# A change to a kernel

A Trainium2 kernel in raw Bass. Each change is traced through the code before it is run; then its result is given, and at the end why.

## The inputs

From the reference program:

~~~python
D_MODEL = 1024
BATCH = 1
SEQ = 256
DEPTH = 1
HEAD_DIM = 64
BRANCH_WIDTH = D_MODEL // 2
N_BRANCHES = 4
N_HEADS = BRANCH_WIDTH // HEAD_DIM
SSM_HEADS = N_HEADS
SSM_GROUPS = 2
SSM_STATE = 128
SSM_CONV = 4
SSM_CHUNK = 256
SSM_BC = SSM_GROUPS * SSM_STATE
SSM_CONV_DIM = BRANCH_WIDTH + 2 * SSM_BC
MOBA_BLOCK = 256
MOBA_TOPK = 3
MOBA_Q_CHUNK = 64
FOX_Q_BLOCK = 128
SWA_WINDOW = 128
SWA_KV_HEADS = 2
REL_BUCKETS = 32
REL_MAX_EXACT = REL_BUCKETS // 2
REL_MAX_DISTANCE = 1024
N_BIAS_HEADS = 2 * N_HEADS
D_FF = 256 * math.ceil(8 * D_MODEL / 3 / 256)
NORM_EPS = 1e-6
SPLIT_SIZES = (
    BRANCH_WIDTH,
    SSM_CONV_DIM,
    SSM_HEADS,
    3 * BRANCH_WIDTH,
    3 * BRANCH_WIDTH,
    N_HEADS,
    BRANCH_WIDTH,
    2 * SWA_KV_HEADS * HEAD_DIM,
    N_BRANCHES * D_MODEL,
)
D_IN_PROJ = sum(SPLIT_SIZES)
SPLIT_POINTS = [int(v) for v in np.cumsum(SPLIT_SIZES)[:-1]]
D_CONV = 1024
CONV_WIDTH = 31
RWKV_HEAD = 64
RWKV_HEADS = D_MODEL // RWKV_HEAD
def setup_inputs(seed=0):
    out = dict(first_inputs(seed))
    for name, value in second_inputs(seed + 1).items():
        if name != "x":
            out[name + "_2"] = value
    return out
def setup_inputs(seed=0):
    import zlib
    import numpy as np
    out = dict(_drawn_inputs(seed))
    spreads = {}
    factors = {'conv_b': 4.322,
     'sinks': 4.054,
     'ada_b_2': 8.0,
     'conv_b_2': 8.0,
     'conv_ln_g_2': 6.812,
     'conv_ln_b_2': 64.0,
     'rwkv_w2_2': 8.0,
     'rwkv_a0_2': 8.0,
     'rwkv_k_k_2': 18.558,
     'rwkv_k_a_2': 6.25,
     'rwkv_gn_g_2': 4.464,
     'rwkv_gn_b_2': 59.559}
    for name, (base, spread) in spreads.items():
        noise = np.random.default_rng([zlib.crc32(name.encode()), seed]).standard_normal(out[name].shape)
        drawn = base * np.exp(spread * noise) if base else spread * noise
        out[name] = jnp.asarray(drawn.astype(out[name].dtype))
    for name, factor in factors.items():
        out[name] = (out[name] * factor).astype(out[name].dtype)
    return out
~~~

## The kernel

This version passes the check below. Parts that the changes do not touch are left out, as marked.

~~~python
import math
from contextlib import ExitStack
import numpy as np
import concourse.bass as bass
from concourse import mybir
F32 = mybir.dt.float32
ACT = mybir.ActivationFunctionType
ALU = mybir.AluOpType
AX = mybir.AxisListType
T = 256
D = 1024
P = 128
KT = D // P
TT = T // P
W = 512
HD = 64
NH = W // HD
PAIRS = NH // 2
N_BR = 4
GROUPS = 2
D_FF = 2816
FF_TILES = D_FF // P
# ... lines 23 to 38 left out
def columns(*fields):
    at, out = 0, {}
# ... lines 41 to 44 left out
PCOL, NPCOL = columns(("norm_mix", KT), ("norm_ffn", KT), ("norm_final", KT), ("norm_g", KT),
# ... lines 46 to 49 left out
RCOL, NRCOL = columns(("dt_bias", NH), ("forget_bias", NH), ("a_log", NH), ("sinks", NH))
CCOL, NCCOL = columns(("ident", P), ("flip", P), ("upper", P), ("ones", P), ("upper2", P),
# ... lines 52 to 55 left out
NKEPT = CCOL["onehot"]
NFIRST = CCOL["off_first"]
# ... lines 58 to 97 left out
    def __init__(self, sem, by=1):
        self.sem, self.by, self.n, self.value = sem, by, 0, {}
    def step(self, name):
        self.n += self.by
        assert self.value.get(name, self.n) == self.n, name
        self.value[name] = self.n
        return self.sem, self.by
    def upto(self, name):
        return self.sem, self.value.get(name, 1)
class Dry:
# ... lines 108 to 110 left out
    scalar_tensor_tensor = tensor_reduce = tensor_tensor_reduce = reciprocal = memset = dma_start = nothing
    wait_ge = then_inc = nothing
def build(nc, a, out):
    with ExitStack() as ctx:
        def sb(name, *shape):
            return ctx.enter_context(nc.sbuf_tensor(name, list(shape), F32))
        def tally(name, by=1):
            return Tally(ctx.enter_context(nc.semaphore(name)), by)
        pe, act, dve, pool = (tally("steps_done_by_" + n) for n in ("pe", "act", "dve", "pool"))
# ... lines 120 to 128 stand in the diff
        to_out = tally("stores_to_out", 16)
        cst = sb("cst", P, NKEPT)
        par = sb("par", P, NPCOL)
        row = sb("row", P, NRCOL)
        bank = [ctx.enter_context(nc.psum_tensor(f"bank{n}", [P, 512], F32)) for n in range(8)]
        slots = sb("slots", P, N_SLOTS, D)
        slot = [slots[:, n, :] for n in range(N_SLOTS)]
        hT = sb("hT", P, KT, T)
        x = sb("x", P, TT, D)
# ... lines 138 to 144 stand in the diff
        padA = sb("padA", P, 30 + T)
        conv = sb("conv", P, T)
        th = sb("th", P, T)
        g_dram = nc.dram_tensor("g_scratch", [2 * NH, 3 * P], F32, kind="Internal")
        cum_dram = nc.dram_tensor("cum_scratch", [2 * NH, 3 * P], F32, kind="Internal")
        def C(name, n=P, rows=P, off=0):
            return cst[0:rows, CCOL[name] + off:CCOL[name] + off + n]
        def PC(name, j=0, n=1):
            return par[:, PCOL[name] + j:PCOL[name] + j + n]
        def view3(ap, n):
            return ap.rearrange("p (a b) -> p a b", b=n)
        def half(n):
            return bank[n][:, 0:T]
        ident, flip, ones = C("ident"), C("flip"), C("ones")
        cT = PC("c", 0, KT)
        pad1 = padA[:, 0:CONV1 - 1 + T]
        quarter = [(t, h) for t in range(TT) for h in range(2)]
        ARENA = 30800
        arena = sb("arena", P, ARENA)
        used = [0]
        def carve(*shape, rows=P):
            n = int(np.prod(shape))
            v = arena[0:rows, used[0]:used[0] + n]
            used[0] += n
            assert used[0] <= ARENA, used[0]
            if len(shape) == 2:
                v = v.rearrange("p (a b) -> p a b", a=shape[0])
            elif len(shape) == 3:
                v = v.rearrange("p (a b c) -> p a b c", a=shape[0], b=shape[1])
            return v
        xn = arena[:, 8 * T:8 * T + TT * D].rearrange("p (t d) -> p t d", t=TT)
# ... lines 176 to 186 left out
        cmask = carve(P)
# ... lines 188 to 192 left out
        cst1 = carve(NFIRST - NKEPT)
        cumT = carve(3 * P)
        wdv = carve(KT, P + 2 * NH)
# ... lines 196 to 205 left out
        acb = carve(2, T)
        cm = carve(2, 3 * P)
# ... lines 208 to 211 left out
        dec = [carve(3 * P) for _ in range(2)]
# ... lines 213 to 215 left out
        rsb = carve(T)
        mixT = carve(KT, T)
        tb = [carve(T) for _ in range(N_BR)]
# ... lines 219 to 229 stand in the diff
        rsc = carve(T)
        low_rank = carve(2 * KT, P)
# ... lines 232 to 238 stand in the diff
        XW = {n: carve(T) for n in "rkv"}
        kkr, kk, rn, t1, kp, aT, bT = (carve(T) for _ in range(7))
        lw, en, odd = (carve(T) for _ in range(3))
# ... lines 242 to 244 left out
        Af = [carve(T) for _ in range(2)]
        Rf = [carve(T) for _ in range(3)]
        Nt, Xs, Gs = (carve(CHUNKS, CHUNK) for _ in range(3))
# ... lines 248 to 266 left out
        S = {b: bank[2 + n] for n, b in enumerate("bcd")}
        O = {"b": bank[7][:, 0:T], "c": bank[7][:, T:], "d": bank[6][:, 0:T], "y": bank[6][:, T:]}
        TURN = {"b": bank[5], "c": bank[2], "d": bank[3]}
        NR = 9
        R_, K_, V_, VAL, GATE, OGP, ROG, GCP, GRP = range(NR)
        LAST = R_PAIRS - 1
        NEXT, OWN = (VAL, GATE, K_, R_, V_), (OGP, ROG, GCP, GRP)
# ... lines 274 to 277 left out
        def proj(w, q):
            return half(PLACE[w, q] % 2)
# ... lines 280 to 286 left out
        def cst2_of(name, n=CHUNK, off=0):
            at = CCOL[name] - NFIRST + off
# ... lines 289 to 298 left out
        def project(e, psum, w, rhs, kt=KT):
            for k in range(kt):
                end = e.matmul(psum, w[:, k * P:(k + 1) * P], rhs[:, k, :], start=k == 0, stop=k == kt - 1)
            return end
        def turn_tokens(e, b, src, k):
            for t in range(TT):
                end = e.transpose(bank[b][:, t * P:(t + 1) * P], src[:, t, k * P:(k + 1) * P], ident)
            return end
# ... lines 307 to 310 left out
        def pe_norm(e, tag):
            e.wait_ge(*dve.upto(f"{tag}.xn1"))
            for k in range(KT):
                if k >= 4:
                    e.wait_ge(*dve.upto(f"{tag}.h{k - 4}"))
                turn_tokens(e, k % 4, xn, k).then_inc(*pe.step(f"{tag}.turn{k}"))
# ... lines 317 to 469 left out
        def pe_mix(e):
            e.wait_ge(*dve.upto("ya.sq"))
            e.wait_ge(*act.upto(f"gate7.{PAIRS - 1}"))
            sum_channels(e, half(0), sqs, W // P).then_inc(*pe.step("ya.sum"))
            for m in range(KT):
                for b in (1, 2, 3, 0):
                    e.wait_ge(*in_slot[b].upto(f"wb{b}.{m}"))
                    if m == 0:
                        if b == 1:
                            e.wait_ge(*act.upto(f"yt.d.{PAIRS - 1}"))
                        if b == 0:
                            e.wait_ge(*dve.upto("ya.y3"))
# ... lines 482 to 540 stand in the diff
            return e.matmul(bank[4][:, T:2 * T], lo2[:, j, :], AL, start=True, stop=True)
        def decay_mm(e):
            for t in range(TT):
# ... lines 544 to 546 left out
        def products(e, out, lhs, rhs):
# ... lines 548 to 556 left out
        def projection(e, w, q):
            n = PLACE[w, q]
            e.wait_ge(*in_slot[w].upto(f"rw{w}.{q}"))
            if n > 1:
                before, pair = ORDER[n - 2]
                if before in (OGP, ROG):
                    e.wait_ge(*dve.upto(f"{'og' if before == OGP else 'rg'}.{pair}"))
                else:
                    name = {VAL: "hv", GATE: "cth", R_: "pad.r", K_: "pad.k", V_: "pad.v", GCP: "gc", GRP: "gr"}[before]
                    e.wait_ge(*act.upto(f"{name}.{pair}"))
            for k in range(KT):
                end = e.matmul(proj(w, q), slot[w][:, k * P:(k + 1) * P], hT[:, k, :], start=k == 0, stop=k == KT - 1)
                if k == KT - 1:
                    end.then_inc(*pe.step(f"p{w}.{q}"))
                yield
# ... lines 572 to 583 left out
        def early_output(e, m):
# ... lines 585 to 591 left out
            if m == 2:
                e.wait_ge(*dve.upto("ln.ms"))
            if m == 3:
                e.wait_ge(*act.upto(f"gc.{LAST}"))
                e.wait_ge(*act.upto(f"gr.{LAST}"))
            for k in range(KT - 2):
# ... lines 598 to 606 stand in the diff
            low_rank_mm(e, 0).then_inc(*pe.step("low.0"))
            for _ in projection(e, R_, 0):
                pass
            e.wait_ge(*in_cst2.upto("cst2"))
# ... lines 611 to 613 left out
            e.wait_ge(*dve.upto("kk.sq.0"))
            e.matmul(half(5), C("pair"), rn, start=True, stop=True).then_inc(*pe.step("kk.sum.0"))
# ... lines 616 to 905 left out
        def act_heads(e, i):
# ... lines 907 to 909 left out
            def exps(hh):
                for n, b in enumerate("bcd"):
                    for t in range(TT):
# ... lines 913 to 918 left out
                        e.activation(Lg[hh][:, n, cols], Lg[hh][:, n, cols], ACT.Exp, bias=mx[:, m:m + 1], scale=-1.0,
                                     accum_out=sm[:, m:m + 1]).then_inc(*act.step(f"e.{b}{hh}.{t}.{i}"))
            def turned(b, hh):
                e.wait_ge(*pe.upto(f"t.{b}{hh}.{i}"))
                if i:
                    e.wait_ge(*pe.upto(f"pv.y0d1.{i - 1}"))
                e.activation(PT[hh]["bcd".index(b)], TURN[b][:, 0:3 * P], ACT.Copy).then_inc(*act.step(f"pt.{b}{hh}.{i}"))
# ... lines 926 to 952 left out
            for n, (b, done) in enumerate((("b", "pv.c0b1"), ("c", "pv.c0b1"), ("d", "pv.y0d1"))):
                e.wait_ge(*pe.upto(f"{done}.{i}"))
                e.activation(YT[1 + n][:, i, :], O[b], ACT.Copy, scale=0.5).then_inc(*act.step(f"yt.{b}.{i}"))
            for j in range(4, 8):
                gate(j)
        def act_mix(e):
# ... lines 959 to 1001 stand in the diff
                e.wait_ge(*dve.upto(f"R.{j - 1}"))
            e.activation(lw, bank[4][:, 0:T], ACT.Tanh, scale=0.5).then_inc(*act.step(f"lw.tanh.{j}"))
            e.activation(aT, bank[4][:, T:2 * T], ACT.Tanh, bias=a0h[:, j:j + 1], scale=0.5).then_inc(*act.step(f"a.tanh.{j}"))
        def act_decays(e, j):
            e.wait_ge(*pe.upto(f"cw.{j}"))
            if j == 0:
                e.wait_ge(*pool.upto("ex.first"))
            e.activation(en, bank[4][:, 0:T], ACT.Exp, bias=mid[:, 0:1], scale=-1.0).then_inc(*act.step(f"en.{j}"))
# ... lines 1010 to 1029 left out
        def act_gate(e, q):
# ... lines 1031 to 1033 left out
            e.activation(cth, proj(GATE, q), ACT.Tanh, scale=0.5).then_inc(*act.step(f"cth.{q}"))
        def act_output(e, j):
            e.wait_ge(*pe.upto(f"O{CHUNKS - 1}.{j}"))
            if j:
                e.wait_ge(*dve.upto(f"YR.{j - 1}"))
            e.activation(Oc, half(6), ACT.Copy).then_inc(*act.step(f"Oc.{j}"))
# ... lines 1040 to 1046 stand in the diff
            act_decays(e, 0)
            act_kk(e, 0)
            act_pad(e, "v", V_, 0)
# ... lines 1050 to 1159 left out
        def dve_scales(e, tag, ms, eps):
            e.wait_ge(*ms)
            e.tensor_scalar(stat[:, 2:4], stat[:, 0:2], 1.0 / D, eps, ALU.mult, ALU.add).then_inc(*dve.step(f"{tag}.ms"))
            e.wait_ge(*act.upto(f"{tag}.sd"))
            e.reciprocal(stat[:, 4:6], stat[:, 2:4]).then_inc(*dve.step(f"{tag}.rs"))
            e.wait_ge(*dve.upto(f"{tag}.rs"))
        def dve_norm(e, tag, weight):
            dve_scales(e, tag, act.upto(f"{tag}.sq{TT - 1}"), 1e-6)
            for t in range(TT):
                e.tensor_scalar(xn[:, t, :], x[:, t, :], stat[:, 4 + t:5 + t], None, ALU.mult).then_inc(*dve.step(f"{tag}.xn{t}"))
            for k in range(KT):
                e.wait_ge(*pe.upto(f"{tag}.turn{k}"))
                e.tensor_scalar(hT[:, k, :], half(k % 4), PC(weight, k), None, ALU.mult).then_inc(*dve.step(f"{tag}.h{k}"))
# ... lines 1173 to 1236 left out
        def dve_heads(e, i):
# ... lines 1238 to 1247 left out
            def maxima(hh):
                for n, b in enumerate("bcd"):
# ... lines 1250 to 1255 left out
                    for t, (at, m) in enumerate(((0, P), (P, T))):
                        add = cm[:, hh, at:at + m] if b == "c" else Hk[:, r, T - m:T]
                        k = 6 * hh + 2 * n + t
                        e.tensor_tensor_reduce(out=Lg[hh][:, n, at + t:at + t + m], in0=S[b][:, at:at + m], in1=add, scale=1.0,
                                               scalar=nsink[:, 2 * i + hh:2 * i + hh + 1] if b == "d" else 3e38, op0=ALU.add, op1=ALU.min,
                                               accum_out=mx[:, k:k + 1]).then_inc(*dve.step(f"mx.{b}{hh}{t}.{i}"))
            def weights(hh):
# ... lines 1263 to 1266 left out
                for n, b in enumerate("bcd"):
                    for t in range(TT):
                        at, m = (0, P) if t == 0 else (P + 1, T)
# ... lines 1270 to 1272 left out
            def turned(hh):
                e.wait_ge(*pe.upto(f"t.c{hh}.{i}"))
                if i:
                    e.wait_ge(*pe.upto(f"pv.c0b1.{i - 1}"))
                e.tensor_copy(PT[hh][1], TURN["c"][:, 0:3 * P]).then_inc(*dve.step(f"pt.c{hh}.{i}"))
# ... lines 1278 to 1329 left out
        def dve_mix(e):
# ... lines 1331 to 1341 left out
            for k in range(W // P):
                e.scalar_tensor_tensor(out=YT[0][:, k, :], in0=YT[0][:, k, :], scalar=PC("ssm_norm", k), in1=rsb,
                                       op0=ALU.mult, op1=ALU.mult).then_inc(*dve.step(f"ya.y{k}"))
            for m in range(KT):
                for b in (1, 2, 3, 0):
                    e.wait_ge(*pe.upto(f"br{b}.{m}"))
                    if m and b == 1:
# ... lines 1349 to 1396 stand in the diff
            e.scalar_tensor_tensor(out=low, in0=low, scalar=PC("mu", 24), in1=padz[:, 1:],
                                   op0=ALU.mult, op1=ALU.add).then_inc(*dve.step("lora.s"))
            e.wait_ge(*dve.upto("lora.s"))
            e.wait_ge(*pool.upto("AL.zero"))
            e.tensor_copy(AL[HD:P, :], low[HD:P, :]).then_inc(*dve.step("AL"))
# ... lines 1402 to 1449 left out
        def taps(e, q, lo, hi):
            for n in range(lo, hi):
                w = par[:, PCOL["conv_k"] + q * CONV2 + n:PCOL["conv_k"] + q * CONV2 + n + 1]
                o, src = odd if n % 2 else CU[:, q, :], padA[:, n:n + T]
# ... lines 1454 to 1722 left out
        def pool_heads(e, i):
# ... lines 1724 to 1729 left out
            for hh in range(2):
# ... lines 1731 to 1735 left out
                e.tensor_copy(Lg[hh][:, 2, P:SROW:LOGIT], nsink[:, r:r + 1].to_broadcast([P, 2])).then_inc(*pool.step(f"sink{hh}.{i}"))
        def pool_mix(e, m):
            e.wait_ge(*dve.upto(f"br3.{m}"))
            e.tensor_tensor(tb[2], tb[2], tb[3], ALU.add).then_inc(*pool.step(f"mix23.{m}"))
            e.wait_ge(*dve.upto(f"br0.{m}"))
            e.tensor_tensor(tb[0], tb[0], tb[1], ALU.add).then_inc(*pool.step(f"mix01.{m}"))
# ... lines 1742 to 1750 stand in the diff
            e.memset(padA[:, :], 0.0).then_inc(*pool.step("pad2.zero"))
            for n in "krv":
                e.memset(pads[n], 0.0).then_inc(*pool.step(f"pad.{n}.zero"))
            e.memset(ex, math.exp(MID)).then_inc(*pool.step("ex.first"))
# ... lines 1755 to 1779 left out
        def load(e, n, src, name, rows=P, width=D):
            return e.dma_start(slot[n][0:rows, 0:width], src).then_inc(*in_slot[n].step(name))
# ... lines 1782 to 1839 left out
        def sp_mix(e):
            free = {0: f"qb.{PAIRS - 1}", 1: f"kb.{PAIRS - 1}", 2: f"vbc.{PAIRS - 1}", 3: f"vbc.{PAIRS - 1}"}
            for m in range(KT):
                for b in (1, 2, 3, 0):
                    e.wait_ge(*pe.upto(f"br{b}.{m - 1}" if m else free[b]))
                    load(e, b, a["w_br"][m * 4 + b, :, :], f"wb{b}.{m}", width=W)
# ... lines 1846 to 1881 stand in the diff
            for j in range(1, R_PAIRS):
                if j < LAST:
                    for w in NEXT:
                        load_projection(w, j + 1)
                for w in OWN:
                    load_projection(w, j)
# ... lines 1888 to 1915 left out
        def sync(e):
            sp_pre(e)
            for i in range(PAIRS):
                sp_heads(e, i)
            sp_mix(e)
            sp_ffn(e)
            sp_rwkv(e)
            sp_out(e)
# ... lines 1924 to 1930 stand in the diff
        def _(e):
            tensor(e)
        @block.scalar
        def _(e):
            scalar(e)
        @block.vector
        def _(e):
            vector(e)
        @block.gpsimd
        def _(e):
            gpsimd(e)
        @block.sync
        def _(e):
# ... lines 1944 to 1950 left out
def layouts(w):
    o = {"x": w["x"][0], "cst": shape_constants(), "rel_bias": w["rel_bias"]}
    par = np.zeros((P, NPCOL), np.float32)
# ... lines 1954 to 1972 left out
    both = lambda s: np.concatenate([wi[:, s:s + HD]] * 2, 1)
# ... lines 1974 to 1996 left out
    lo = np.concatenate([w["rwkv_w2_2"][0], w["rwkv_a2_2"][0]], 0)
# ... lines 1998 to 2012 left out
~~~

## The check

Each version is built for the chip and then run in the instruction-level simulator with its race detector on. The run must end, and the outputs must be finite and agree with the reference within bounds. A version can fail by a data race, a semaphore race, a deadlock, NaN or inf, wrong values, a read of memory that it has not written, or a refusal by the build. The simulator fills memory that was never written with NaN and refuses most reads of bytes that still belong to an earlier tile. The race detector takes semaphore waits and drains, with what follows from them, as order. Queue order serves between TensorE's matmuls and transposes, except in the row-tile case below; on another engine it does not order a compute instruction's write after an earlier compute instruction's read, whatever the distance. It also counts as data races, when nothing orders them, two engines on one PSUM bank and 32-partition quadrant, reads included; two matmuls from different row tiles of one tiling mode into one bank and quadrant; and two Pool instructions in which different Q7 cores both read or both write the same 16 partitions, the cores being counted from each operand's start partition. A wait on an engine's compute instruction covers its earlier compute instructions. Most reads of SBUF or PSUM bytes last written under another tensor's name are refused, padding included.

## Change 1, to the kernel above

~~~diff
--- before.py
+++ after.py
@@ -120,9 +120,9 @@
         N_SLOTS = 12
         in_slot = [tally(f"loads_into_slot{n}", 16) for n in range(N_SLOTS)]
         in_x = [tally(f"loads_into_x{t}", 16) for t in range(TT)]
-        in_ident, in_cst, in_par, in_row, in_relb, in_cst1, in_wdv, in_hk, in_cst2, in_lo2, in_cmask, in_acb, in_cm = (
+        in_ident, in_cst, in_par, in_row, in_relb, in_cst1, in_wdv, in_hk, in_cst2, in_lo2, in_cmask, in_acb, in_cm, in_g = (
             tally("loads_into_" + n, 16)
-            for n in ("ident", "cst", "par", "row", "relb", "cst1", "wdv", "hk", "cst2", "lo2", "cmask", "acb", "cm"))
+            for n in ("ident", "cst", "par", "row", "relb", "cst1", "wdv", "hk", "cst2", "lo2", "cmask", "acb", "cm", "g"))
         in_ada = [tally(f"loads_into_ada{n}", 16) for n in range(2)]
         to_g = tally("stores_to_g", 16)
         to_cum = tally("stores_to_cum", 16)
@@ -138,7 +138,8 @@
         x3T = x[:, :, :].rearrange("p t d -> p (t d)").rearrange("p (k n) -> p k n", n=T)
         adaA = sb("adaA", P, 3 * D)
         stat = sb("stat", P, 6)
-        small = sb("small", P, 56)
+        small = sb("small", P, 64)
+        sums = sb("sums", P, 24)
         warm = sb("warm", P, 1)
         relb = sb("relb", REL_BUCKETS, 2 * NH)
         sc = sb("sc", P, KT)
@@ -219,11 +220,26 @@
         FF_STEP = 2
         FF_TRIPS = FF_TILES // FF_STEP
         ud = [carve(T) for _ in range(FF_STEP)]
-        gu = [carve(T) for _ in range(FF_STEP)]
+        HELD = FF_TILES - 7
+        gu = [carve(T) for _ in range(FF_STEP + 5)]
         tg = [carve(T) for _ in range(FF_STEP)]
+        diag = [carve(P) for _ in range(4)]
+        gsq = arena[:, 24 * T:24 * T + D]
+        x2 = arena[:, 16 * T:16 * T + TT * D].rearrange("p (t d) -> p t d", t=TT)
         mod = small[:, 0:24]
         gs = small[:, 24:32]
         a0h, oka, kah = small[:, 32:40], small[:, 40:48], small[:, 48:56]
+        gsg = small[:, 56:64]
+        def tokens(t):
+            return slice(t * P, (t + 1) * P)
+        def columns_half(h):
+            return slice(h * 512, (h + 1) * 512)
+        def turned(b, k):
+            return bank[b + k // 4][:, k % 4 * P:(k % 4 + 1) * P]
+        def gu_tile(n):
+            return gu[n % 2 if n < 17 else n - 15]
+        def down_slot(n):
+            return (2, 5)[n % 2] if n < 17 else n - 11
         used[0] = 0
         YR, CU, OG, GC, GR = (carve(KT, T) for _ in range(5))
         TW, AL = carve(T), carve(T)
@@ -232,7 +248,6 @@
         lo2, lo2w = low_rank[:, 0:KT, :], low_rank[:, KT:, :]
         cst2 = carve(CCOL["cmask"] - NFIRST)
         padz = carve(1 + T)
-        xg = OG[:, :, :].rearrange("p k n -> p (k n)").rearrange("p (t d) -> p t d", t=TT)
         low = carve(T)
         block2_end = used[0]
         pads = {n: carve(1 + T) for n in ("r", "k", "v")}
@@ -482,59 +497,112 @@
                     else:
                         e.wait_ge(*dve.upto(f"br{b}.{m - 1}"))
                     project(e, half(b), slot[b][:, 0:W], YT[b], kt=W // P).then_inc(*pe.step(f"br{b}.{m}"))
-        def rows_times(e, w, lhs, start, stop):
-            for n, (t, h) in enumerate(quarter):
-                end = e.matmul(bank[4 + n][:, :], lhs[:, t * P:(t + 1) * P], w[:, h * 512:(h + 1) * 512],
-                               start=start, stop=stop)
+        def rows_times(e, t, w, lhs, start, stop):
+            for h in range(2):
+                end = e.matmul(bank[4 + 2 * t + h][:, :], lhs[:, tokens(t)], w[:, columns_half(h)], start=start, stop=stop)
+            return end
+        def turn_scaled(e, b, src, t, by):
+            for k in range(KT):
+                end = e.matmul(turned(b, k), src[:, t, k * P:(k + 1) * P], by, start=True, stop=True)
             return end
         def pe_w_out(e):
             for k in range(KT):
                 e.wait_ge(*in_slot[4 + k].upto(f"wo{k}"))
                 e.wait_ge(*pool.upto(f"mix.{k}"))
-                rows_times(e, slot[4 + k], mixT[:, k, :], k == 0, k == KT - 1).then_inc(*pe.step(f"out{k}"))
+                end = rows_times(e, 0, slot[4 + k], mixT[:, k, :], k == 0, k == KT - 1)
+            end.then_inc(*pe.step("out.first"))
+            for k in range(KT):
+                if k == 4:
+                    e.wait_ge(*dve.upto("norm2.diag0"))
+                    turn_scaled(e, 0, x, 0, diag[0]).then_inc(*pe.step("norm2.turn0"))
+                rows_times(e, 1, slot[4 + k], mixT[:, k, :], k == 0, k == KT - 1).then_inc(*pe.step(f"out{k}"))
+        def modulation(e, n):
+            if n == 0:
+                e.wait_ge(*dve.upto(f"ada5.{PAIRS - 1}"))
+            e.matmul(bank[2 * (n % 2)][:, T:2 * T], ones, adaA[:, n * T:(n + 1) * T], start=True, stop=True).then_inc(*pe.step(f"mod.mm{n}"))
+        def half_project(e, psum, w, t):
+            for k in range(KT):
+                end = e.matmul(psum[:, tokens(t)], w[:, k * P:(k + 1) * P], hT[:, k, tokens(t)], start=k == 0, stop=k == KT - 1)
+            return end
+        def pe_ffn_first(e):
+            e.wait_ge(*act.upto("norm2.h3.0"))
+            e.wait_ge(*dve.upto("norm2.h7.0"))
+            for f in range(FF_STEP):
+                for n, what in enumerate("gu"):
+                    e.wait_ge(*in_slot[3 * f + n].upto(f"w{what}{f}.0"))
+                    half_project(e, half(2 * f + n), slot[3 * f + n], 0)
+            e.wait_ge(*dve.upto("norm2.diag1"))
+            turn_scaled(e, 4, x, 1, diag[1]).then_inc(*pe.step("norm2.turn1"))
+            modulation(e, 0)
+            modulation(e, 1)
+            e.wait_ge(*act.upto("norm2.h3.1"))
+            e.wait_ge(*dve.upto("norm2.h7.1"))
+            for f in range(FF_STEP):
+                for n, what in enumerate("gu"):
+                    half_project(e, half(2 * f + n), slot[3 * f + n], 1).then_inc(*pe.step(f"{what}{f}.0"))
         def pe_ffn(e):
-            e.wait_ge(*dve.upto(f"ada5.{PAIRS - 1}"))
-            for j in range(24):
-                end = e.matmul(bank[3][:, T + j:T + j + 1], adaA[:, j * P:(j + 1) * P], ones[:, 0:1], start=True, stop=True)
-            end.then_inc(*pe.step("mod.mm"))
-            pe_norm(e, "norm2")
-            e.wait_ge(*dve.upto("x1.3"))
+            def down(t, n):
+                return rows_times(e, t, slot[down_slot(n)], gu_tile(n), n == 0, n == FF_TILES - 1)
+            pe_ffn_first(e)
             for i in range(FF_TRIPS):
+                if i:
+                    for f in range(FF_STEP):
+                        e.wait_ge(*dve.upto(f"tg2.{f}.{i - 1}"))
+                        n = 2 * i + f
+                        if n <= 13:
+                            e.wait_ge(*dve.upto(f"mod.x{n - 2}"))
+                        if n < 12:
+                            modulation(e, n)
+                        e.wait_ge(*in_slot[3 * f].upto(f"wg{f}.{i}"))
+                        project(e, half(2 * f), slot[3 * f], hT).then_inc(*pe.step(f"g{f}.{i}"))
+                        e.wait_ge(*in_slot[3 * f + 1].upto(f"wu{f}.{i}"))
+                        e.wait_ge(*act.upto(f"ud{f}.{i - 1}"))
+                        project(e, half(2 * f + 1), slot[3 * f + 1], hT).then_inc(*pe.step(f"u{f}.{i}"))
                 for f in range(FF_STEP):
-                    for n, what in enumerate("gu"):
-                        e.wait_ge(*in_slot[3 * f + n].upto(f"w{what}{f}.{i}"))
-                        if i == 0:
-                            e.wait_ge(*dve.upto("mod"))
-                        elif what == "g":
-                            e.wait_ge(*dve.upto(f"tg2.{f}.{i - 1}"))
-                        else:
-                            e.wait_ge(*act.upto(f"ud{f}.{i - 1}"))
-                        project(e, half(2 * f + n), slot[3 * f + n], hT).then_inc(*pe.step(f"{what}{f}.{i}"))
-                for f in range(FF_STEP):
-                    e.wait_ge(*in_slot[3 * f + 2].upto(f"wd{f}.{i}"))
+                    n = 2 * i + f
+                    e.wait_ge(*in_slot[down_slot(n)].upto(f"wd{n}"))
                     e.wait_ge(*dve.upto(f"gu{f}.{i}"))
-                    rows_times(e, slot[3 * f + 2], gu[f], i == 0 and f == 0, i == FF_TRIPS - 1 and f == FF_STEP - 1).then_inc(*pe.step(f"down{f}.{i}"))
+                    end = down(0, n)
+                    if n < HELD:
+                        down(1, n).then_inc(*pe.step(f"down{n}"))
+                    if n == FF_TILES - 2:
+                        down(1, HELD).then_inc(*pe.step(f"down{HELD}"))
+            end.then_inc(*pe.step("down.first"))
         def pe_norm34(e):
-            e.wait_ge(*in_slot[N_SLOTS - 2].upto("g_row"))
-            for h in range(2):
-                end = e.matmul(bank[h][:, :], ones[0:1, :], slot[N_SLOTS - 2][0:1, h * 512:(h + 1) * 512], start=True, stop=True)
-            end.then_inc(*pe.step("g_final"))
-            e.wait_ge(*dve.upto("norm3.x3"))
-            for k in range(KT):
-                if k >= 4:
-                    e.wait_ge(*act.upto(f"norm3.h{k - 4}"))
-                turn_tokens(e, 2 + k % 4, xg, k).then_inc(*pe.step(f"norm3.turn{k}"))
-            e.wait_ge(*dve.upto("norm4.x1"))
-            for k in range(KT):
-                if k >= 4:
-                    e.wait_ge(*dve.upto(f"norm4.s{k - 4}"))
-                turn_tokens(e, (6, 7, 0, 1)[k % 4], xn, k).then_inc(*pe.step(f"norm4.turn{k}"))
+            def down(n):
+                return rows_times(e, 1, slot[down_slot(n)], gu_tile(n), False, n == FF_TILES - 1).then_inc(*pe.step(f"down{n}"))
+            def low_rank_half(t):
+                for k in range(KT):
+                    if t and k < 4:
+                        e.wait_ge(*act.upto(f"norm4.s{k}.{t}"))
+                    elif t:
+                        e.wait_ge(*dve.upto(f"norm4.s{k}.{t}"))
+                    end = e.matmul(half(5)[:, tokens(t)], slot[N_SLOTS - 1][:, k * P:(k + 1) * P], hT[:, k, tokens(t)],
+                                   start=k == 0, stop=k == KT - 1)
+                return end
+            for n in range(HELD + 1, FF_TILES - 1):
+                down(n)
+            e.wait_ge(*dve.upto("norm4.diag0"))
+            turn_scaled(e, 4, x2, 0, diag[1]).then_inc(*pe.step("norm4.turn0"))
+            e.wait_ge(*dve.upto("norm3.diag0"))
+            turn_scaled(e, 2, x2, 0, diag[0]).then_inc(*pe.step("norm3.turn0"))
+            down(FF_TILES - 1)
             e.wait_ge(*in_slot[N_SLOTS - 1].upto("wlora"))
-            e.wait_ge(*act.upto("norm3.h7"))
-            for k in range(KT):
-                e.wait_ge(*dve.upto(f"norm4.s{k}"))
-                end = e.matmul(half(5), slot[N_SLOTS - 1][:, k * P:(k + 1) * P], hT[:, k, :], start=k == 0, stop=k == KT - 1)
-            end.then_inc(*pe.step("lora"))
+            e.wait_ge(*act.upto("norm4.s3.0"))
+            e.wait_ge(*dve.upto("norm4.s7.0"))
+            low_rank_half(0)
+            e.wait_ge(*in_slot[VAL].upto("rw%d.0" % VAL))
+            half_project(e, proj(VAL, 0), slot[VAL], 0)
+            e.wait_ge(*in_slot[GATE].upto("rw%d.0" % GATE))
+            half_project(e, proj(GATE, 0), slot[GATE], 0)
+            e.wait_ge(*dve.upto("norm4.diag1"))
+            turn_scaled(e, 6, x2, 1, diag[3]).then_inc(*pe.step("norm4.turn1"))
+            low_rank_half(1).then_inc(*pe.step("lora"))
+            half_project(e, proj(VAL, 0), slot[VAL], 1).then_inc(*pe.step(f"p{VAL}.0"))
+            e.wait_ge(*act.upto("norm3.h7.0"))
+            e.wait_ge(*dve.upto("norm3.diag1"))
+            turn_scaled(e, 2, x2, 1, diag[2]).then_inc(*pe.step("norm3.turn1"))
+            half_project(e, proj(GATE, 0), slot[GATE], 1).then_inc(*pe.step(f"p{GATE}.0"))
         def low_rank_mm(e, j):
             for t in range(TT):
                 e.matmul(bank[4][:, t * P:(t + 1) * P], TW[:, t * P:(t + 1) * P], lo2w[:, j, :], start=True, stop=True)
@@ -598,9 +666,8 @@
                 e.matmul(half(b), slot[s][:, k * P:(k + 1) * P], YR[:, k, :], start=k == 0, stop=False)
                 yield
         def pe_first(e):
-            for w in (VAL, GATE, K_):
-                for _ in projection(e, w, 0):
-                    pass
+            for _ in projection(e, K_, 0):
+                pass
             e.wait_ge(*in_lo2.upto("w0"))
             e.wait_ge(*act.upto("TW"))
             e.wait_ge(*dve.upto("AL"))
@@ -959,43 +1026,66 @@
             sqrt_table(e, "ya")
             e.wait_ge(*dve.upto("ya.ms"))
             e.activation(rsb, rsb, ACT.Sqrt).then_inc(*act.step("ya.sd"))
+        def act_squares(e, tag, t, src, rows, at):
+            for h in range(2):
+                n = 2 * t + h
+                e.wait_ge(*dve.upto(f"{rows}.{n}"))
+                e.activation(xn[:, t, columns_half(h)], src[:, t, columns_half(h)], ACT.Square,
+                             accum_out=sums[:, at + n:at + n + 1]).then_inc(*act.step(f"{tag}.sq{n}"))
         def act_norm2(e):
             e.wait_ge(*act.upto("ya.table"))
             sqrt_table(e, "norm2")
             for t in range(TT):
-                e.wait_ge(*dve.upto(f"x1.{2 * t + 1}"))
-                e.activation(xn[:, t, :], x[:, t, :], ACT.Square, accum_out=stat[:, t:t + 1]).then_inc(*act.step(f"norm2.sq{t}"))
-            e.wait_ge(*dve.upto("norm2.ms"))
-            e.activation(stat[:, 2:4], stat[:, 2:4], ACT.Sqrt).then_inc(*act.step("norm2.sd"))
+                act_squares(e, "norm2", t, x, "x1", 0)
+                e.wait_ge(*dve.upto(f"norm2.ms{t}"))
+                e.activation(sums[:, 4 + t:5 + t], sums[:, 4 + t:5 + t], ACT.Sqrt, scale=1.0 / D).then_inc(*act.step(f"norm2.sd{t}"))
+                e.wait_ge(*pe.upto(f"norm2.turn{t}"))
+                for k in range(4):
+                    e.activation(hT[:, k, tokens(t)], turned(4 * t, k), ACT.Copy, scale=PC("norm_ffn", k)).then_inc(*act.step(f"norm2.h{k}.{t}"))
         def act_ffn(e):
             for i in range(FF_TRIPS):
                 for f in range(FF_STEP):
+                    n = 2 * i + f
                     e.wait_ge(*pe.upto(f"g{f}.{i}"))
                     if i:
                         e.wait_ge(*dve.upto(f"gu{f}.{i - 1}"))
                     e.activation(tg[f], half(2 * f), ACT.Tanh, scale=0.5).then_inc(*act.step(f"tg{f}.{i}"))
                     e.wait_ge(*pe.upto(f"u{f}.{i}"))
                     e.activation(ud[f], half(2 * f + 1), ACT.Copy, scale=0.5).then_inc(*act.step(f"ud{f}.{i}"))
+                if i == 6:
+                    e.wait_ge(*in_g.upto("g"))
+                    e.activation(gsq, gsq, ACT.Square).then_inc(*act.step("g.sq"))
         def act_norm34(e):
+            def deviations(t):
+                e.wait_ge(*dve.upto(f"norm3.ms{t}"))
+                e.activation(sums[:, 20 + t:21 + t], sums[:, 16 + t:17 + t], ACT.Sqrt, scale=1.0 / D).then_inc(*act.step(f"norm3.sd{t}"))
+                e.wait_ge(*dve.upto(f"norm4.ms{t}"))
+                e.activation(sums[:, 22 + t:23 + t], sums[:, 22 + t:23 + t], ACT.Sqrt).then_inc(*act.step(f"norm4.sd{t}"))
+            def scaled(t):
+                e.wait_ge(*pe.upto(f"norm4.turn{t}"))
+                for k in range(4):
+                    e.activation(hT[:, k, tokens(t)], turned(4 + 2 * t, k), ACT.Identity, bias=mod[:, k:k + 1],
+                                 scale=gsg[:, k:k + 1]).then_inc(*act.step(f"norm4.s{k}.{t}"))
             sqrt_table(e, "norm3")
-            for t in range(TT):
-                e.wait_ge(*dve.upto(f"x2.{2 * t + 1}"))
-                e.activation(xn[:, t, :], x[:, t, :], ACT.Square, accum_out=stat[:, t:t + 1]).then_inc(*act.step(f"norm3.sq{t}"))
-            e.wait_ge(*dve.upto("norm3.ms"))
-            e.activation(stat[:, 2:4], stat[:, 2:4], ACT.Sqrt).then_inc(*act.step("norm3.sd"))
-            for t in range(TT):
-                e.wait_ge(*dve.upto(f"norm3.x{2 * t + 1}"))
-                e.activation(xn[:, t, :], xg[:, t, :], ACT.Square, accum_out=stat[:, t:t + 1]).then_inc(*act.step(f"norm4.sq{t}"))
-            e.wait_ge(*dve.upto("norm4.ms"))
-            e.activation(stat[:, 2:4], stat[:, 2:4], ACT.Sqrt).then_inc(*act.step("norm4.sd"))
-            for k in range(KT):
-                e.wait_ge(*pe.upto(f"norm3.turn{k}"))
-                e.activation(x3T[:, k, :], half(2 + k % 4), ACT.Copy).then_inc(*act.step(f"norm3.h{k}"))
+            act_squares(e, "norm3", 0, x2, "x2", 8)
+            deviations(0)
+            e.wait_ge(*dve.upto("gsg"))
+            scaled(0)
+            act_squares(e, "norm3", 1, x2, "x2", 8)
+            e.wait_ge(*pe.upto("norm3.turn0"))
+            act_residual(e, 0, 0, 3)
+            deviations(1)
+            act_residual(e, 0, 3, 5)
+            scaled(1)
+            act_residual(e, 0, 5, 8)
             e.wait_ge(*pe.upto("lora"))
             e.wait_ge(*pool.upto("padz.zero"))
             e.activation(padz[:, 1:], half(5), ACT.Copy).then_inc(*act.step("lora.pad"))
             e.wait_ge(*dve.upto("lora.s"))
             e.activation(TW[0:HD, :], low[0:HD, :], ACT.Tanh).then_inc(*act.step("TW"))
+        def act_residual(e, t, lo, hi):
+            for k in range(lo, hi):
+                e.activation(x3T[:, k, tokens(t)], turned(2, k), ACT.Copy, scale=PC("norm_final", k)).then_inc(*act.step(f"norm3.h{k}.{t}"))
         def act_low_rank(e, j):
             e.wait_ge(*pe.upto(f"low.{j}"))
             if j:
@@ -1040,7 +1130,10 @@
             e.activation(osq, half(6), ACT.Square, scale=HD ** -0.5).then_inc(*act.step(f"osq.{j}"))
         def act_first(e):
             act_value(e, 0)
+            e.wait_ge(*pe.upto("norm3.turn1"))
+            act_residual(e, 1, 0, 4)
             act_gate(e, 0)
+            act_residual(e, 1, 4, 8)
             act_pad(e, "k", K_, 0)
             act_low_rank(e, 0)
             act_pad(e, "r", R_, 0)
@@ -1349,48 +1442,91 @@
                         e.wait_ge(*pool.upto(f"mix.{m - 1}"))
                     e.scalar_tensor_tensor(out=tb[b], in0=gates[:, m + b * KT, :], scalar=1.0, in1=half(b),
                                            op0=ALU.add, op1=ALU.mult).then_inc(*dve.step(f"br{b}.{m}"))
+        def dve_norm2(e, t):
+            e.wait_ge(*pe.upto("out7" if t else "out.first"))
+            for h in range(2):
+                n, half_row = 2 * t + h, x[:, t, columns_half(h)]
+                e.tensor_tensor(half_row, bank[4 + n][:, :], half_row, ALU.add).then_inc(*dve.step(f"x1.{n}"))
+            e.wait_ge(*act.upto(f"norm2.sq{2 * t + 1}"))
+            e.tensor_scalar(sums[:, 4 + t:5 + t], sums[:, 2 * t:2 * t + 1], sums[:, 2 * t + 1:2 * t + 2], 1e-6 * D,
+                            ALU.add, ALU.add).then_inc(*dve.step(f"norm2.ms{t}"))
+            e.wait_ge(*act.upto(f"norm2.sd{t}"))
+            e.reciprocal(sums[:, 6 + t:7 + t], sums[:, 4 + t:5 + t]).then_inc(*dve.step(f"norm2.rs{t}"))
+            e.wait_ge(*dve.upto(f"norm2.rs{t}"))
+            e.tensor_scalar(diag[t], ident, sums[:, 6 + t:7 + t], None, ALU.mult).then_inc(*dve.step(f"norm2.diag{t}"))
+            e.wait_ge(*pe.upto(f"norm2.turn{t}"))
+            for k in range(4, KT):
+                e.tensor_scalar(hT[:, k, tokens(t)], turned(4 * t, k), PC("norm_ffn", k), None, ALU.mult).then_inc(*dve.step(f"norm2.h{k}.{t}"))
+        def dve_modulation(e, n):
+            e.wait_ge(*pe.upto(f"mod.mm{n}"))
+            for j in range(2):
+                end = e.tensor_tensor_reduce(out=tb[0][:, j * P:(j + 1) * P], in0=bank[2 * (n % 2)][:, T + j * P:T + (j + 1) * P], in1=ident,
+                                             scale=1.0, scalar=0.0, op0=ALU.mult, op1=ALU.add, accum_out=mod[:, 2 * n + j:2 * n + j + 1])
+            end.then_inc(*dve.step(f"mod.x{n}"))
         def dve_ffn(e):
-            e.wait_ge(*pe.upto("out7"))
-            for n, (t, h) in enumerate(quarter):
-                half_row = x[:, t, h * 512:(h + 1) * 512]
-                e.tensor_tensor(half_row, bank[4 + n][:, :], half_row, ALU.add).then_inc(*dve.step(f"x1.{n}"))
-            dve_norm(e, "norm2", "norm_ffn")
-            e.wait_ge(*pe.upto("mod.mm"))
-            e.tensor_tensor(mod, bank[3][:, T:T + 24], PC("ada_b", 0, 24), ALU.add).then_inc(*dve.step("mod"))
-            e.wait_ge(*dve.upto("mod"))
-            e.scalar_tensor_tensor(out=gs, in0=mod[:, KT:2 * KT], scalar=1.0, in1=PC("norm_g", 0, KT),
-                                   op0=ALU.add, op1=ALU.mult).then_inc(*dve.step("gs"))
+            for t in range(TT):
+                dve_norm2(e, t)
             e.tensor_scalar(a0h, PC("a0", 0, KT), 0.5, None, ALU.mult).then_inc(*dve.step("a0h"))
             e.tensor_scalar(oka, PC("k_a", 0, KT), -0.5, 1.0, ALU.mult, ALU.add).then_inc(*dve.step("oka"))
             e.tensor_scalar(kah, PC("k_a", 0, KT), 0.5, None, ALU.mult).then_inc(*dve.step("kah"))
             for i in range(FF_TRIPS):
                 for f in range(FF_STEP):
+                    n = 2 * i + f
                     e.wait_ge(*act.upto(f"tg{f}.{i}"))
                     e.scalar_tensor_tensor(out=tg[f], in0=tg[f], scalar=1.0, in1=half(2 * f),
                                            op0=ALU.add, op1=ALU.mult).then_inc(*dve.step(f"tg2.{f}.{i}"))
                     e.wait_ge(*dve.upto(f"tg2.{f}.{i}"))
                     e.wait_ge(*act.upto(f"ud{f}.{i}"))
-                    if i:
-                        e.wait_ge(*pe.upto(f"down{f}.{i - 1}"))
-                    e.tensor_tensor(gu[f], tg[f], ud[f], ALU.mult).then_inc(*dve.step(f"gu{f}.{i}"))
+                    if 1 < n < 17:
+                        e.wait_ge(*pe.upto(f"down{n - 2}"))
+                    e.tensor_tensor(gu_tile(n), tg[f], ud[f], ALU.mult).then_inc(*dve.step(f"gu{f}.{i}"))
+                    if n < 12:
+                        dve_modulation(e, n)
+                    if n == 12:
+                        e.wait_ge(*dve.upto("mod.x11"))
+                        e.tensor_tensor(mod, mod, PC("ada_b", 0, 24), ALU.add).then_inc(*dve.step("mod"))
+                        e.wait_ge(*dve.upto("mod"))
+                        e.scalar_tensor_tensor(out=gs, in0=mod[:, KT:2 * KT], scalar=1.0, in1=PC("norm_g", 0, KT),
+                                               op0=ALU.add, op1=ALU.mult).then_inc(*dve.step("gs"))
+                        e.wait_ge(*dve.upto("gs"))
+                        e.tensor_tensor(gsg, gs, PC("norm_final", 0, KT), ALU.mult).then_inc(*dve.step("gsg"))
         def dve_norm34(e):
-            e.wait_ge(*pe.upto(f"down1.{FF_TRIPS - 1}"))
-            for n, (t, h) in enumerate(quarter):
-                half_row = x[:, t, h * 512:(h + 1) * 512]
-                e.tensor_tensor(half_row, bank[4 + n][:, :], half_row, ALU.add).then_inc(*dve.step(f"x2.{n}"))
-            dve_scales(e, "norm3", act.upto("norm3.sq1"), 1e-6)
-            e.wait_ge(*pe.upto("g_final"))
-            for n, (t, h) in enumerate(quarter):
-                c = slice(h * 512, (h + 1) * 512)
-                e.scalar_tensor_tensor(out=xg[:, t, c], in0=x[:, t, c], scalar=stat[:, 4 + t:5 + t], in1=bank[h][:, :],
-                                       op0=ALU.mult, op1=ALU.mult).then_inc(*dve.step(f"norm3.x{n}"))
-            dve_scales(e, "norm4", act.upto("norm4.sq1"), 1e-6)
             for t in range(TT):
-                e.tensor_scalar(xn[:, t, :], xg[:, t, :], stat[:, 4 + t:5 + t], None, ALU.mult).then_inc(*dve.step(f"norm4.x{t}"))
-            for k in range(KT):
-                e.wait_ge(*pe.upto(f"norm4.turn{k}"))
-                e.tensor_scalar(hT[:, k, :], half((6, 7, 0, 1)[k % 4]), gs[:, k:k + 1], mod[:, k:k + 1],
-                                ALU.mult, ALU.add).then_inc(*dve.step(f"norm4.s{k}"))
+                e.wait_ge(*pe.upto(f"down{FF_TILES - 1}" if t else "down.first"))
+                for h in range(2):
+                    n, c = 2 * t + h, columns_half(h)
+                    e.tensor_tensor(x2[:, t, c], bank[4 + n][:, :], x[:, t, c], ALU.add).then_inc(*dve.step(f"x2.{n}"))
+                e.wait_ge(*act.upto("g.sq"))
+                for h in range(2):
+                    n, c = 2 * t + h, columns_half(h)
+                    e.wait_ge(*act.upto(f"norm3.sq{n}"))
+                    if h:
+                        e.tensor_scalar(sums[:, 16 + t:17 + t], sums[:, 8 + n - 1:8 + n], sums[:, 8 + n:9 + n], 1e-6 * D,
+                                        ALU.add, ALU.add).then_inc(*dve.step(f"norm3.ms{t}"))
+                        e.wait_ge(*dve.upto(f"norm4.sum{n - 1}"))
+                    e.tensor_tensor_reduce(out=xn[:, t, c], in0=xn[:, t, c], in1=gsq[:, c], scale=1.0,
+                                           scalar=sums[:, 12 + n - 1:12 + n] if h else 0.0, op0=ALU.mult, op1=ALU.add,
+                                           accum_out=sums[:, 12 + n:13 + n]).then_inc(*dve.step(f"norm4.sum{n}"))
+                n = 2 * t + 1
+                e.wait_ge(*dve.upto(f"norm3.ms{t}"))
+                e.reciprocal(sums[:, 18 + t:19 + t], sums[:, 16 + t:17 + t]).then_inc(*dve.step(f"norm3.r{t}"))
+                e.wait_ge(*dve.upto(f"norm4.sum{n}"))
+                e.wait_ge(*dve.upto(f"norm3.r{t}"))
+                e.tensor_scalar(sums[:, 22 + t:23 + t], sums[:, 12 + n:13 + n], sums[:, 18 + t:19 + t], 1e-6,
+                                ALU.mult, ALU.add).then_inc(*dve.step(f"norm4.ms{t}"))
+                e.wait_ge(*act.upto(f"norm3.sd{t}"))
+                e.reciprocal(sums[:, 20 + t:21 + t], sums[:, 20 + t:21 + t]).then_inc(*dve.step(f"norm3.rs{t}"))
+                e.wait_ge(*act.upto(f"norm4.sd{t}"))
+                e.reciprocal(sums[:, 22 + t:23 + t], sums[:, 22 + t:23 + t]).then_inc(*dve.step(f"norm4.rs{t}"))
+                e.wait_ge(*dve.upto(f"norm3.rs{t}"))
+                e.wait_ge(*dve.upto(f"norm4.rs{t}"))
+                e.tensor_scalar(diag[1 + 2 * t], ident, sums[:, 20 + t:21 + t], sums[:, 22 + t:23 + t],
+                                ALU.mult, ALU.mult).then_inc(*dve.step(f"norm4.diag{t}"))
+                e.tensor_scalar(diag[2 * t], ident, sums[:, 20 + t:21 + t], None, ALU.mult).then_inc(*dve.step(f"norm3.diag{t}"))
+                e.wait_ge(*pe.upto(f"norm4.turn{t}"))
+                for k in range(4, KT):
+                    e.tensor_scalar(hT[:, k, tokens(t)], turned(4 + 2 * t, k), gsg[:, k:k + 1], mod[:, k:k + 1],
+                                    ALU.mult, ALU.add).then_inc(*dve.step(f"norm4.s{k}.{t}"))
             e.wait_ge(*act.upto("lora.pad"))
             e.tensor_tensor(low, padz[:, 0:T], padz[:, 1:], ALU.subtract).then_inc(*dve.step("lora.d"))
             e.wait_ge(*dve.upto("lora.d"))
@@ -1742,9 +1878,8 @@
             e.wait_ge(*pool.upto(f"mix01.{m}"))
             e.tensor_tensor(mixT[:, m, :], tb[0], tb[2], ALU.add).then_inc(*pool.step(f"mix.{m}"))
         def pool_norm34(e):
-            e.wait_ge(*dve.upto("x2.3"))
+            e.wait_ge(*pe.upto("out7"))
             e.memset(low_rank[:, KT:, :], 0.0).then_inc(*pool.step("lo2w.zero"))
-            e.wait_ge(*act.upto("norm3.h7"))
             e.memset(TW, 1.0).then_inc(*pool.step("TW.one"))
             e.memset(AL, 0.0).then_inc(*pool.step("AL.zero"))
             e.memset(padz, 0.0).then_inc(*pool.step("padz.zero"))
@@ -1846,36 +1981,34 @@
             for k, step in enumerate(("qc", "kc", "qd", "xs", "zs", "gate6", "gate7", "gate5")):
                 e.wait_ge(*pe.upto(f"{step}.{PAIRS - 1}"))
                 load(e, 4 + k, a["w_out"][k * P:(k + 1) * P, :], f"wo{k}")
-            e.wait_ge(*pe.upto("out6"))
-            e.dma_start(slot[N_SLOTS - 2][0:1, :], a["g_final"]).then_inc(*in_slot[N_SLOTS - 2].step("g_row"))
-            e.wait_ge(*pe.upto("out7"))
+        def sp_block2_constants(e):
+            e.dma_start(gsq, a["g_final"].to_broadcast([P, D])).then_inc(*in_g.step("g"))
             load(e, N_SLOTS - 1, a["w_lora"], "wlora")
+            e.dma_start(cst2, a["cst"][:, NFIRST:CCOL["cmask"]]).then_inc(*in_cst2.step("cst2"))
+            e.dma_start(lo2, a["lora2"].rearrange("k p n -> p k n")).then_inc(*in_lo2.step("lo2"))
+            e.wait_ge(*pool.upto("lo2w.zero"))
+            e.dma_start(lo2w[0:HD, :, :], a["lora2"][:, 0:HD, :].rearrange("k p n -> p k n")).then_inc(*in_lo2.step("w2"))
+            e.dma_start(lo2w[HD:HD + 1, :, :], a["w0"].rearrange("o (k n) -> o k n", n=P)).then_inc(*in_lo2.step("w0"))
         def sp_ffn(e):
             free = (f"br0.{KT - 1}", f"br1.{KT - 1}", f"br2.{KT - 1}", f"br3.{KT - 1}", "out0", "out1")
             for i in range(FF_TRIPS):
+                if i == 3:
+                    sp_block2_constants(e)
                 for f in range(FF_STEP):
                     for n, what in enumerate("gu"):
                         e.wait_ge(*pe.upto(f"{what}{f}.{i - 1}" if i else free[3 * f + n]))
                         load(e, 3 * f + n, a["w_gu"][2 * (i * FF_STEP + f) + n, :, :], f"w{what}{f}.{i}")
-                    e.wait_ge(*pe.upto(f"down{f}.{i - 1}" if i else free[3 * f + 2]))
-                    row0 = (i * FF_STEP + f) * P
-                    load(e, 3 * f + 2, a["w_down"][row0:row0 + P, :], f"wd{f}.{i}")
+                    n = FF_STEP * i + f
+                    e.wait_ge(*pe.upto(free[3 * f + 2] if n < 2 else f"down{n - 2}" if n < 17 else f"out{down_slot(n) - 4}"))
+                    load(e, down_slot(n), a["w_down"][n * P:(n + 1) * P, :], f"wd{n}")
         def sp_rwkv(e):
-            e.wait_ge(*dve.upto("x2.3"))
-            e.dma_start(cst2, a["cst"][:, NFIRST:CCOL["cmask"]]).then_inc(*in_cst2.step("cst2"))
-            e.dma_start(lo2, a["lora2"].rearrange("k p n -> p k n")).then_inc(*in_lo2.step("lo2"))
             end = FF_TRIPS - 1
-            free = {VAL: f"g1.{end}", GATE: f"u1.{end}", K_: f"u0.{end}", R_: f"g0.{end}", V_: f"down0.{end}",
-                    OGP: f"down1.{end}", ROG: "out2", GCP: "out3", GRP: "out4"}
+            free = {VAL: f"g1.{end}", GATE: f"u1.{end}", K_: f"u0.{end}", R_: f"g0.{end}", V_: "down16",
+                    OGP: "down15", ROG: "down17", GCP: "down18", GRP: "down19"}
             def load_projection(w, j):
                 e.wait_ge(*pe.upto(f"p{w}.{j - 1}" if j else free[w]))
                 load(e, w, a["w_rwkv"][j * NR + w, :, :], f"rw{w}.{j}")
-            for w in (VAL, GATE):
-                load_projection(w, 0)
-            e.wait_ge(*pool.upto("lo2w.zero"))
-            e.dma_start(lo2w[0:HD, :, :], a["lora2"][:, 0:HD, :].rearrange("k p n -> p k n")).then_inc(*in_lo2.step("w2"))
-            e.dma_start(lo2w[HD:HD + 1, :, :], a["w0"].rearrange("o (k n) -> o k n", n=P)).then_inc(*in_lo2.step("w0"))
-            for w in (K_, R_, V_) + OWN:
+            for w in (VAL, GATE, K_, R_, V_) + OWN:
                 load_projection(w, 0)
             for w in NEXT:
                 load_projection(w, 1)
@@ -1924,7 +2057,7 @@
         for program in (tensor, scalar, vector, gpsimd, sync):
             program(Dry())
         for t in (pe, act, dve, pool, *in_slot, *in_x, in_ident, in_cst, in_par, in_row, in_relb, in_cst1, in_wdv, in_hk, in_cst2,
-                  in_lo2, in_cmask, in_acb, in_cm, *in_ada, to_g, to_cum, to_out):
+                  in_lo2, in_cmask, in_acb, in_cm, in_g, *in_ada, to_g, to_cum, to_out):
             t.n = 0
         block = ctx.enter_context(nc.Block())
         @block.tensor
~~~

### Trace

1. Hunks in order.
 - Semaphores: `in_g` is added, to the reset list too.
 - Buffers: `small` 56→64, new `sums` [P,24], `gu` 2→7 tiles, four `diag` tiles. `gsq` is arena columns 6144:7168 and `x2` is 4096:6144. `xg` is removed.
 - PE: token halves in `pe_w_out`; modulation in banks 0 and 2, columns 256:512; scaled turns; `down` for half 1 partly held back; VAL and GATE projected inside `pe_norm34`.
 - ACT: half-row squares, half of the evacuations, the residual split in pieces.
 - DVE: per-half statistics, `diag`, and `mod` by a diagonal extraction.
 - Pool: the memsets now wait only for `out7`.
 - SP: constants move to FFN trip 3, with new `down_slot` waits.

2. `sums` indices: norm2 squares 0..3, ms 4..5, rs 6..7; norm3 squares 8..11; norm4 sums 12..15; ms 16..17; r 18..19; 20..21 and 22..23 for the deviations. The maximum of 24 columns fits and nothing overlaps.

3. `pe_w_out`. The first loop fills banks 4 and 5, then `out.first`. DVE adds from banks 4/5 while PE fills 6/7. At k=4 PE waits `norm2.diag0` and turns into banks 0/1. Are those still read by `br*.7`? PE has waited `mix.7`, and Pool waits `br3.7` and `br0.7`, the last DVE step of the trip, so they are free. `norm2.diag0` needs only `out.first` and ACT's squares and square root (`norm2.sd0`), so no cycle forms.

4. Evacuation of norm2, t=0: ACT reads k 0..3, bank 0; DVE reads k 4..7, bank 1. For t=1 these are banks 4 and 5. Different banks keep ACT and DVE apart. PE waits `norm2.h3.0` and `norm2.h7.0` before `half_project` into banks 0..3, and `h3.1`, `h7.1` before anything reaches banks 4/5 again.

5. Scaling algebra. `turn_scaled` uses `src[:, t, k*P:(k+1)*P]` as stationary and a diagonal as moving: out[channel, token] = x[token, channel]·rs[token]. The epsilon is 1e-6·D before `scale=1.0 / D`, hence 1e-6.

6. Modulation. `ones` against `adaA[:, n*T:(n+1)*T]` gives column sums in every partition. Multiplying by `ident` and adding picks column 128j+p, which equals the old matrix product. Twelve times 256 is 3072, all of `adaA`; columns 2n+j run 0..23. `ada5` is awaited at n=0. Does `start=True` hurt a neighbour in bank 0? At n=0 and 1 the t=0 group has finished and t=1 starts its own; only bits are cleared, not data, by the PSUM page of the Trainium skill.

7. Bank conflicts on modulation. Trip 1, f=0, n=2: PE waits `tg2.0.0` and `mod.x0` before writing bank 0. `tg2.0.0` follows ACT's `tg0.0`. DVE's `mod.x2` comes after `gu0.1`, hence after `g0.1` completed; PE next writes bank 0 at n=4, behind `mod.x2`. At n=12 and 13 the waits are `mod.x10` and `mod.x11`, the last reads. ACT's `tg0.2` needs `g0.2`, itself behind `mod.x2`, so two readers never meet.

8. `tb[0]` is scratch in `dve_modulation`. Pool's last read of it is `mix01.7`/`mix.7`, which precede `out.first`, awaited by DVE. Between successive n, the DVE wait on `tg2` covers the older write. `mod` is changed only after `mod.x11`; `gs` and `gsg` are chained by waits.

9. Down-projection, HELD=15. n=0: slot 2, gu[0]. n=15: slot 5, gu[1]; n=16: slot 2, gu[0]; n=17..21: slots 6..10, gu[2..6]. DVE waits `down{n-2}` for 1<n<17; n=16 waits `down14`. Half 1 of n=15 is issued at n=20, n=16..20 in `pe_norm34`, then 21. Nothing overwrites gu[0] or gu[1] after 16. Slots 6..10 wait `out2`..`out6`, steps of the second loop, which is their last reader. Each half accumulates 22 tiles with one start.

10. Cycle check: DVE at n=2i waits `down{2i-2}`, issued in trip i-1. PE at trip i waits on DVE results of trip i-1. SP's wd load at n waits `down{n-2}`, whose weights it loaded earlier. ACT at i=6 waits `in_g`, queued at i=3. SP there waits `lo2w.zero`, which needs only `out7`. No cycle.

11. Reload waits for RWKV: V_ slot 2 → `down16`; OGP slot 5 → `down15`; ROG, GCP, GRP slots 6, 7, 8 → `down17`, `down18`, `down19`. All match step 9. `wlora` goes to slot 11, last read at `out7`, which precedes the `g…` steps SP waited on.

12. norm3/norm4 arithmetic: r = 1/(Σx²+1e-6·D); Σx²g²·r + 1e-6 is the second mean square plus epsilon. `diag[1 + 2 * t]` holds the product and `diag[2 * t]` the first scale; PE uses 1, 0, 3, 2 for norm4.0, norm3.0, norm4.1, norm3.1. `gsg` includes `norm_final`. This agrees with the old formula.

13. Banks in the tail. norm4.turn0 takes banks 4/5 after `norm4.diag0`, behind DVE's `x2.0`, `x2.1`. norm3.turn0 takes 2/3, behind `gu1.10`, which follows every reader. `low_rank_half(0)` writes bank 5 after `s3.0` and `s7.0`. norm4.turn1 takes 6/7 after `norm4.diag1`. norm3.turn1 waits `norm3.h7.0`. VAL and GATE use banks 0/1, also free.

14. `x3T` aliases `x`. Does ACT overwrite `x[:, 1, :]` before DVE adds it? `act_residual(e, 0, 0, 3)` follows squares of t=1, which wait `x2.3`; later reads use `x2`. Closed.

15. ACT/PE order in the tail: ACT waits norm4.turn1, PE waits `norm4.diag1`, DVE waits `norm4.sd1`, issued earlier on ACT in `deviations(1)`. PE then waits `norm3.h7.0`, which ACT reaches before `lora`. `act_value(e, 0)` waits for a projection PE issued before that turn. It terminates.

16. Early memsets and loads: TW is 10240:10496, AL follows, `low_rank` 11008:13056. Block 1 tiles live after `out7` are `tb`, `ud`, `gu`, `tg`, `diag`. Their offsets depend on carves left out; so do the sum against ARENA and the place of `ex`. They are carved last in their block, after wide tiles. The printed lines show no overlap.

17. Operands: `ACT.Copy` with a [P,1] scale, and `ACT.Identity` with pointer bias and scale, have the operand form the Trainium skill gives for ACTIVATE; the skill says Copy gets special operand handling but not what it is. This stays a small risk.

18. Weighing: no printed line leads to a failure. The riskiest access is the shared use of bank 0/2 by modulation, gate projection, ACT and DVE, closed by `e.wait_ge(*dve.upto(f"mod.x{n - 2}"))` with the `tg2` wait. The residue is the unseen arena layout under the early memsets. The forecast is that the version passes.

Verdict before the run: it passes the check (chance of passing: 77 in 100).

### Result

The version passed the check. It also gave the right result on a Trainium2 chip.

## Why change 1 passed

A near version failed with a data race:

~~~text
PsumBankConflict: PSUM bank conflict (core 0): PE WRITE(bank2) and the earlier DVE READ(bank2) both use PSUM bank 2, partitions 0-31, and nothing orders them: the earlier instruction is DVE instruction #472 and engine PE is only synchronized with DVE instructions through #469.
Prior Instruction I-7239 : DVE TENSOR_TENSOR_REDUCE out=[dt.float32@arena_set+21584:[[30800, 128], [1, 128]], dt.float32@small_set+23:[[64, 128], [1, 1]]] in=[dt.float32@bank2_set+384:[[512, 128], [1, 128]], dt.float32@cst_set:[[771, 128], [1, 128]], 0, 1] isa_opcode=174 verify=True op_name=TENSOR_TENSOR_REDUCE rd1_en=True subdim=0 shape=CustomDveShape.TTSS imm2=0.0 row=2 perf_max=0 stateful=False 
[cut]
~~~

From that version to this one:

~~~diff
--- before.py
+++ after.py
@@ -550,5 +550,5 @@
                         e.wait_ge(*dve.upto(f"tg2.{f}.{i - 1}"))
                         n = 2 * i + f
-                        if n <= 12:
+                        if n <= 13:
                             e.wait_ge(*dve.upto(f"mod.x{n - 2}"))
                         if n < 12:
~~~

The place that could most easily have broken is banks 0 and 2. `modulation` writes columns `T:2 * T` of `bank[2 * (n % 2)]`, and the gate projection of the next tile of the same parity writes columns 0:256 of that bank. The checker's rule works by PSUM bank and 32-partition quadrant, so disjoint columns do not help; the PSUM page says the same of the chip.

The line that keeps it right is `e.wait_ge(*dve.upto(f"mod.x{n - 2}"))` under `if n <= 13:`. The last modulations are n=10 and n=11, so the waits must run to tile 13. The `tg2` wait is too early, because `dve_modulation(e, n)` comes after both `tg2` and `gu`.

The near version stopped at `n <= 12`. Its message names a DVE read of bank2 at column 384, accumulating into `small` column 23. That is T + P and 2·11 + 1, the second reduction of n=11 and DVE #472. PE was synchronized only through #469, likely `gu1.5`, which PE awaits before tile 11's down-projection. The PE write is not named by tile; it is likely `g1.6`, tile 13 into `half(2)`. With 13 included, PE waits for `mod.x11` first.

The trace in hindsight. The forecast was right. Step 7 decided it: it gave n=12 and 13 the waits `mod.x10` and `mod.x11`, "the last reads", and the near version failed where the second was missing. Step 16 rested on left-out carves and guessed that block 1's tiles lie after wide ones; the pass settles in the simulator that the early memsets and loads hit nothing live. Step 13's placing of VAL and GATE in banks 0/1 leans on `PLACE`, which is not printed. Step 17's doubt about the operand forms is settled by the build and the right result on the chip.

To carry over. When a side computation shares PSUM banks with a software-pipelined loop, check that the wait guarding its last reads extends past its last trip by the reuse distance (here tiles 0..11, distance 2, so waits through 13), and count the bank as shared even when the columns are disjoint.
